# A change to a kernel

A Trainium2 kernel in raw Bass. Each change is traced through the code before it is run; then its result is given, and at the end why.

## The inputs

From the reference program:

~~~python
D_MODEL = 1024
BATCH = 1
SEQ = 512
DEPTH = 1
N_Q_HEADS = 16
N_KV_HEADS = 4
HEAD_DIM = 64
WINDOW = 128
ATTN_BLOCK = 128
ROPE_THETA = 500000.0
ROPE_DIM = HEAD_DIM // 4
HGRN_HEADS = 8
HGRN_DK = 128
HGRN_DV = 128
HGRN_CHUNK = 64
D_FF = 2816
ATTN_WIDTH = N_Q_HEADS * HEAD_DIM
KV_WIDTH = N_KV_HEADS * HEAD_DIM
HGRN_KWIDTH = HGRN_HEADS * HGRN_DK
HGRN_VWIDTH = HGRN_HEADS * HGRN_DV
IN_WIDTHS = (ATTN_WIDTH, KV_WIDTH, KV_WIDTH, HGRN_KWIDTH, HGRN_KWIDTH, HGRN_VWIDTH, HGRN_VWIDTH, D_MODEL, D_MODEL)
D_IN = sum(IN_WIDTHS)
DEEPNORM_ALPHA = (2 * DEPTH) ** 0.25
DEEPNORM_BETA = (8 * DEPTH) ** -0.25
LN_EPS = 1e-5
RMS_EPS = 1e-6
NEG_INF = -1e30
_first_inputs = first_inputs
_narrow_inputs = first_inputs
MIX_WIDTH = D_MODEL // 2
N_BRANCH = 4
EPS = 1e-6
RWKV_HEAD_DIM = 64
RWKV_HEADS = MIX_WIDTH // RWKV_HEAD_DIM
RWKV_DECAY_LORA = 64
RWKV_A_LORA = 64
RWKV_G_LORA = 128
RWKV_DECAY_SCALE = 0.6065306597
RWKV_GN_EPS = 64e-5
GLA_HEADS = 4
GLA_DV = MIX_WIDTH
def setup_inputs(seed=0):
    out = dict(first_inputs(seed))
    for name, value in second_inputs(seed + 1).items():
        if name != "x":
            out[name + "_2"] = value
    for name, value in third_inputs(seed + 2).items():
        if name != "x":
            out[name + "_3"] = value
    return out
def setup_inputs(seed=0):
    import zlib
    import numpy as np
    out = dict(_drawn_inputs(seed))
    spreads = {}
    factors = {'mlstm_i_bias_2': 200.0,
     'gm_ln_g_3': 25.336,
     'gm_ln_b_3': 27.659,
     'gm_b_s_3': 25.994,
     'fox_b_f_3': 46.544,
     'final_norm_g_3': 21.509,
     'ffn_norm_g_3': 3.215,
     'ffn_conv_b_3': 3.1,
     'fox_w_qkvf_3': 8.0,
     'fox_w_o_3': 8.0}
    for name, (base, spread) in spreads.items():
        noise = np.random.default_rng([zlib.crc32(name.encode()), seed]).standard_normal(out[name].shape)
        drawn = base * np.exp(spread * noise) if base else spread * noise
        out[name] = __import__('jax').numpy.asarray(drawn.astype(out[name].dtype))
    for name, factor in factors.items():
        out[name] = (out[name] * factor).astype(out[name].dtype)
    return out
~~~

## The kernel

This version passes the check below. Parts that the changes do not touch are left out, as marked.

~~~python
from contextlib import ExitStack
import math
import numpy as np
import concourse.bass as bass
from concourse import mybir
F32 = mybir.dt.float32
F32R = mybir.dt.float32r
ACT = mybir.ActivationFunctionType
ALU = mybir.AluOpType
AX_X = mybir.AxisListType.X
P = 128
S = 512
# ... lines 13 to 119 left out
    def wait(self, eng, name, r=0):
        eng.wait_ge(self.sem, r * len(self.names) + self.names.index(name) + 1)
# ... lines 122 to 135 left out
    def wait(self, eng, name, r=0):
        eng.wait_ge(self.sem, self.at(name, r))
# ... lines 138 to 167 left out
    def wait(self, eng, k):
        if self.ready:
            sem, count = self.ready
            eng.wait_ge(sem, count(k))
class Ring:
    RAW, SLOTS = 2, 3
    LOADED, READY = 4, 2
    def __init__(self, nc, stack):
# ... lines 176 to 181 left out
        self.rounded, self.parted, self.used = (stack.enter_context(nc.semaphore(f"w_{n}")) for n in ("rounded", "parted", "used"))
# ... lines 183 to 257 left out
class Ahead:
# ... lines 259 to 278 left out
    def tensor_share(self, pe, r, share, shares):
        n = self.per * DT // shares
# ... lines 281 to 293 left out
def windowed(c, name, x, w_d, y, box, qb, kb, vb, sinks, next_inputs, following):
    nc = c.nc
    scale, pairs, units, wide = 0.125, DT, 8, 2 * P
    with Stage(nc, name) as st:
# ... lines 298 to 305 left out
        scored, topped, scaled, maxed, sunk, exped, summed, inverted, normed, transposed, copied, weighed, stored, outed, parted = (
            st.sem(n) for n in ("scored", "topped", "scaled", "maxed", "sunk", "exped", "summed", "inverted", "normed", "transposed",
                                "copied", "weighed", "stored", "outed", "parted"))
# ... lines 309 to 317 left out
        steps = [(n, k) for n in range(len(tiles)) for k in range(DT)]
# ... lines 319 to 352 left out
        with nc.Block() as block:
# ... lines 354 to 357 left out
            def _(pe):
# ... lines 359 to 389 left out
                def weigh(U):
# ... lines 391 to 396 left out
                    if i == 0 and p:
                        pe.wait_ge(stored, p)
# ... lines 399 to 437 left out
            def _(act):
# ... lines 439 to 470 left out
                def store(p):
# ... lines 472 to 474 left out
                    act.activation(out[:, :], o[:, :], ACT.Copy).then_inc(stored, 1)
# ... lines 476 to 496 left out
            def _(dve):
# ... lines 498 to 524 left out
                def split(p):
                    dve.wait_ge(stored, p + 1)
# ... lines 527 to 566 left out
def forgetting(c, name, x, w_d, y, forget, box, following):
    nc = c.nc
    scale, pairs, units = 0.125, DT, 8
    with Stage(nc, name) as st:
# ... lines 571 to 579 left out
        scored, topped, maxed, exped, inverted, normed, transposed, copied, weighed, stored, outed, parted = (
            st.sem(n) for n in ("scored", "topped", "maxed", "exped", "inverted", "normed", "transposed", "copied", "weighed",
                                "stored", "outed", "parted"))
# ... lines 583 to 609 left out
        with nc.Block() as block:
# ... lines 611 to 626 left out
            def _(pe):
# ... lines 628 to 657 left out
                def weigh(U):
# ... lines 659 to 663 left out
                    if i == 0 and p:
                        pe.wait_ge(stored, p)
# ... lines 666 to 703 left out
            def _(act):
# ... lines 705 to 745 left out
                def store(p):
# ... lines 747 to 749 left out
                    act.activation(out[:, :], o[:, :], ACT.Copy).then_inc(stored, 1)
# ... lines 751 to 776 left out
            def _(dve):
# ... lines 778 to 785 left out
                def split(p):
                    dve.wait_ge(stored, p + 1)
# ... lines 788 to 830 left out
    def wait(self, eng, name, r, i=None):
        i = self.per[name] - 1 if i is None else i
        eng.wait_ge(self.sems[name], r * self.per[name] + i + 1)
def rwkv(c, name, x, w_d, up_d, y, lora, keep, kept, spare, gate_d, part_out, pad, following):
    nc = c.nc
    with Stage(nc, name) as st:
# ... lines 837 to 848 left out
        steps = LEVELS - 1
        ev = Events(st, lora_up=1, gates=1, kshifted=1, squared=1, normed=1, decays=1, exps=1, clamped=1, rooted=1, hats=1,
# ... lines 851 to 854 left out
                    centred=1, csquared=1, varied=1, croot=1, scaled=1, affine=1, stored=1)
        ring, gate_left = c.ring, st.sem("gate_left")
        ahead = Ahead(st, c, x, w_d, 4, [pad[:, n, 1:] for n in range(3)], [b[7][:, :]])
        beside = {}
# ... lines 859 to 873 left out
        with nc.Block() as block:
# ... lines 875 to 1005 left out
            def _(act):
# ... lines 1007 to 1016 left out
                def body(p, first, last_round):
                    if not first:
                        ev.wait(act, "stored", p - 1)
# ... lines 1020 to 1075 left out
            def _(dve):
# ... lines 1077 to 1091 left out
                def body(p, first, last_round):
# ... lines 1093 to 1191 left out
                    ev.done(dve.tensor_tensor(y.lo[:, p, :], kn[:, :], y.value[:, p, :], ALU.subtract), "stored")
# ... lines 1193 to 1233 left out
    def tensor(self, pe, after=None):
# ... lines 1235 to 1251 left out
    def scalar(self, act):
        for s, t, p in self.pieces:
            if s + 1 == self.ends[t]:
                self.act_epilogue(act, t)
            self.flow.ring.round(act, s + Ring.SLOTS)
    def vector(self, dve, q):
        for s, t, p in self.pieces:
            if s + 1 == self.ends[t]:
                self.dve_epilogue(dve, q, t)
            self.flow.rest(dve, s + Ring.SLOTS)
# ... lines 1262 to 1270 left out
class SwiGLU(Linear):
    def __init__(self, flow, name, w_d, x, hidden, n, gate, together=1):
        super().__init__(flow, name, [[Piece(part, x, w_d[t, :, part, :], DT) for part in range(2)] for t in range(n)], together)
        self.hidden, self.gate, self.gated = hidden, gate, self.sem("gated")
        hidden.comes(flow.done, self.first)
    def act_epilogue(self, act, t):
        self.wait_made(act, t)
        self.wait_scratch(act, t)
        act.activation(self.gate[:, self.parity(t), :], self.acc(t, 0), ACT.Silu).then_inc(self.gated, 1)
    def dve_epilogue(self, dve, q, t):
        prod = self.gate[:, self.parity(t), :]
        dve.wait_ge(self.gated, t + 1)
# ... lines 1283 to 1285 left out
class ConvGLU(Linear):
    def __init__(self, flow, name, w_d, x, hidden, n, rs, pad, gate, conv, gate_w, gate_b, val_w=None, val_b=None):
        super().__init__(flow, name, [[Piece(part, x, w_d[t, :, part, :], DT) for part in range(2)] for t in range(n)])
        self.hidden, self.rs, self.pad, self.gate, self.conv = hidden, rs, pad, gate, conv
        self.taps = [(gate_w, gate_b, gate)] + ([(val_w, val_b, conv)] if val_w else [])
        self.padded, self.tapped, self.convolved, self.gated = (self.sem(n) for n in ("padded", "tapped", "convolved", "gated"))
# ... lines 1292 to 1301 left out
    def scalar(self, act):
        for s, t, p in self.pieces:
            gate = self.gate[:, self.parity(t), :]
            if p.bank == 0:
                self.tap(act, t, 0)
            else:
                act.wait_ge(self.convolved, t + 1)
                act.activation(gate, gate, ACT.Silu).then_inc(self.gated, 1)
                if len(self.taps) > 1:
                    self.tap(act, t, 1)
            self.flow.ring.round(act, s + Ring.SLOTS)
    def vector(self, dve, q):
        for s, t, p in self.pieces:
# ... lines 1315 to 1331 left out
            if side == 1:
                dve.wait_ge(self.gated, t + 1)
# ... lines 1334 to 1336 left out
class MergeOver(Linear):
    def __init__(self, flow, name, w_d, branch, gates, so_far, pair):
        super().__init__(flow, name, [row_pieces(0, branch, w_d[t], DT) for t in range(DT)])
# ... lines 1340 to 1350 left out
class Centred(Linear):
    def __init__(self, flow, name, w_d, src, kt, x, alpha, total, squares, sq, landed=None):
        super().__init__(flow, name, [row_pieces(0, src, w_d[t], kt) for t in range(DT)])
# ... lines 1354 to 1375 left out
    def __init__(self, flow, name, before, x, rs, small, g, b, pair=None, sq=None):
        self.flow, self.name, self.before, self.x, self.pair, self.rs, self.small = flow, name, before, x, pair, rs, small
# ... lines 1378 to 1386 left out
        f, before, ones = self.flow, self.before, self.flow.c.tab("ones")
# ... lines 1388 to 1400 left out
    def scalar(self, act, q):
        f, x = self.flow, self.x
        act.preload_act_table_set("natural_log_exp_and_others")
        act.wait_ge(self.stated, 1)
        act.activation(self.small[:, :], f.stat[:, 0, :], ACT.Square, scale=1.0 / D).then_inc(self.msq, 1)
        act.wait_ge(self.varied, 1)
        q(act.activation(self.rs[:, :], self.rs[:, :], ACT.Ln))
        act.activation(self.rs[:, :], self.rs[:, :], ACT.Exp, scale=-0.5).then_inc(self.rooted, 1)
        for k in range(DT + 1):
            if k < DT:
                act.wait_ge(self.scaled, k + 1)
                act.activation(x[:, k, :], x[:, k, :], ACT.Identity, scale=self.g(k), bias=self.b(k)).then_inc(self.normed, 1)
            if k:
                act.wait_ge(self.normed, k)
                if self.pair is not None:
                    act.activation(self.pair.hi[:, k - 1, :], x[:, k - 1, :], ACT.Copy).then_inc(self.hid, 1)
                else:
                    if k >= 3:
                        act.wait_ge(self.summed, k - 2)
                    act.activation(self.sq[:, (k - 1) % 2, :], x[:, k - 1, :], ACT.Square).then_inc(self.squared, 1)
    def vector(self, dve, q):
        f, x = self.flow, self.x
        dve.wait_ge(self.stated, 1)
        q(dve.tensor_scalar(self.rs[:, :], f.stat[:, 1, :], 1.0 / D, 1e-5, ALU.mult, ALU.add))
        dve.wait_ge(self.msq, 1)
        dve.tensor_tensor(self.rs[:, :], self.rs[:, :], self.small[:, :], ALU.subtract).then_inc(self.varied, 1)
        ahead, behind = 3, 2
        for k in range(DT + ahead + behind):
            if k < DT:
                dve.scalar_tensor_tensor(x[:, k, :], f.stat[:, 0, :], -1.0 / D, x[:, k, :], ALU.mult, ALU.add).then_inc(self.centred, 1)
            j = k - ahead
            if 0 <= j < DT:
                if j == 0:
                    dve.wait_ge(self.rooted, 1)
                dve.wait_ge(self.centred, j + 1)
                dve.tensor_tensor(x[:, j, :], x[:, j, :], self.rs[:, :], ALU.mult).then_inc(self.scaled, 1)
            if j >= behind and self.pair is not None:
                self.rest(dve, j - behind)
# ... lines 1439 to 1442 left out
class Residual(Linear):
    def __init__(self, flow, name, w_d, src, kt, x, squares, sq, g=None, pair=None, gf=None, squares_f=None, landed=None):
        super().__init__(flow, name, [row_pieces(0, src, w_d[t], kt) for t in range(DT)])
# ... lines 1446 to 1490 left out
    def __init__(self, flow, name, before, squares, rs, count, width=D, bank=0):
        self.flow, self.before, self.squares, self.rs, self.count, self.width = flow, before, squares, rs, count, width
# ... lines 1493 to 1498 left out
    def scalar(self, act, q):
        act.preload_act_table_set("natural_log_exp_and_others")
        act.wait_ge(self.varied, 1)
        q(act.activation(self.rs[:, :], self.rs[:, :], ACT.Ln))
        act.activation(self.rs[:, :], self.rs[:, :], ACT.Exp, scale=-0.5).then_inc(self.rooted, 1)
    def vector(self, dve):
        dve.wait_ge(self.stated, 1)
        dve.tensor_scalar(self.rs[:, :], self.flow.stat[:, self.bank, :], 1.0 / self.width, 1e-6, ALU.mult, ALU.add).then_inc(self.varied, 1)
        dve.wait_ge(self.rooted, 1)
class RootTwice:
    def __init__(self, flow, name, before, r1, rs):
        self.flow, self.before, self.r1, self.rs = flow, before, r1, rs
# ... lines 1511 to 1517 left out
    def scalar(self, act, q):
        act.preload_act_table_set("natural_log_exp_and_others")
        for n, out in enumerate((self.r1, self.rs)):
            act.wait_ge(self.varied, n + 1)
            q(act.activation(out[:, :], out[:, :], ACT.Ln))
            act.activation(out[:, :], out[:, :], ACT.Exp, scale=-0.5).then_inc(self.rooted, 1)
    def vector(self, dve, q):
        f, r1, rs = self.flow, self.r1, self.rs
        dve.wait_ge(self.stated, 1)
        dve.tensor_scalar(r1[:, :], f.stat[:, 0, :], 1.0 / D, 1e-6, ALU.mult, ALU.add).then_inc(self.varied, 1)
        dve.wait_ge(self.rooted, 1)
        q(dve.scalar_tensor_tensor(rs[:, :], f.stat[:, 1, :], 1.0 / D, r1[:, :], ALU.mult, ALU.mult))
        q(dve.tensor_tensor(rs[:, :], rs[:, :], r1[:, :], ALU.mult))
        dve.tensor_scalar(rs[:, :], rs[:, :], 1e-6, None, ALU.add).then_inc(self.varied, 1)
        dve.wait_ge(self.rooted, 2)
        dve.tensor_tensor(rs[:, :], rs[:, :], r1[:, :], ALU.mult).then_inc(self.ready, 1)
        dve.wait_ge(self.ready, 1)
# ... lines 1535 to 1541 left out
    def scalar(self, act):
        for k in range(self.n):
            act.wait_ge(self.scaled, k + 1)
            act.activation(self.pair.hi[:, k, :], self.tmp[:, k % 2, :], ACT.Copy, scale=self.g(k)).then_inc(self.hid, 1)
# ... lines 1546 to 1549 left out
    def vector(self, dve):
        for k in range(self.n):
            if k >= 2:
                self.rest(dve, k - 2)
                dve.wait_ge(self.flow.done, self.first + k - 1)
            dve.tensor_tensor(self.tmp[:, k % 2, :], self.x[:, k, :], self.rs[:, :], ALU.mult).then_inc(self.scaled, 1)
        for k in range(max(0, self.n - 2), self.n):
            self.rest(dve, k)
class Scaled(Linear):
    def __init__(self, flow, name, w_d, x, n, out, rs=None, tmp=None, func=None, together=1):
        super().__init__(flow, name, [row_pieces(0, x, w_d[t], DT) for t in range(n)], together)
# ... lines 1561 to 1574 left out
class Inputs(Linear):
    def __init__(self, flow, name, sources, x, outs, biases=None, together=1):
        super().__init__(flow, name, [row_pieces(0, x, source, DT) for source in sources], together)
# ... lines 1578 to 1591 left out
    def scalar(self, act, k):
        act.wait_ge(self.landed[k // 2], 16)
        act.activation(self.pair.hi[:, k, :], self.x[:, k, :], ACT.Copy).then_inc(self.hid, 1)
    def vector(self, dve, k):
        dve.wait_ge(self.hid, k + 1)
        dve.tensor_tensor(self.pair.lo[:, k, :], self.x[:, k, :], self.pair.value[:, k, :], ALU.subtract).then_inc(self.parted, 1)
# ... lines 1598 to 1626 left out
    def tensor(self, pe, after=None):
# ... lines 1628 to 1645 left out
    def scalar(self, act):
        f = self.flow
        act.wait_ge(self.placed, 1)
        for r in range(self.CHUNKS):
            for j in range(self.PIECES):
                s = self.s0 + self.PIECES * r + j
                if j == self.PIECES - 1:
                    for t in range(TT):
                        if t < TT - 1:
                            act.wait_ge(self.made, (TT - 1) * r + t + 1)
                        else:
                            act.wait_ge(f.ring.used, s + 1)
                        act.activation(self.v[:, TT * r:TT * (r + 1), t, :], self.acc(r, t).rearrange("p (m f) -> p m f", m=TT),
                                       ACT.Gelu_apprx_tanh, scale=self.column[:, t, :]).then_inc(self.gelued, 1)
                f.ring.round(act, s + Ring.SLOTS)
    def vector(self, dve):
        f = self.flow
        for r in range(self.CHUNKS):
            for j in range(self.PIECES):
                if j == self.PIECES - 1:
                    for t in range(TT):
                        dve.wait_ge(self.gelued, TT * r + t + 1)
                        dve.bn_stats(self.rows[:, t, 6 * r:6 * r + 6], self.v[:, TT * r:TT * (r + 1), t, :]).then_inc(f.done, 1)
                f.rest(dve, self.s0 + self.PIECES * r + j + Ring.SLOTS)
class Gate:
    GROUPS, PER = 8, 2
    def __init__(self, flow, name, v, rows, u, ws, bs, wsum, shift, mean, rstd, mixed, pair):
# ... lines 1673 to 1685 left out
        self.landed, self.varied, self.rooted, self.ready, self.masked, self.summed, self.made, self.gated, self.hid = (
            st.sem(f"{name}_{n}") for n in
            ("landed", "varied", "rooted", "ready", "masked", "summed", "made", "gated", "hid"))
# ... lines 1689 to 1720 left out
    def scalar(self, act, q):
        act.preload_act_table_set("natural_log_exp_and_others")
        act.wait_ge(self.varied, 1)
        q(act.activation(self.rstd[:, :, :], self.rstd[:, :, :], ACT.Ln))
        act.activation(self.rstd[:, :, :], self.rstd[:, :, :], ACT.Exp, scale=-0.5).then_inc(self.rooted, 1)
        for m in range(self.n):
            act.wait_ge(self.gated, m + 1)
            act.activation(self.pair.hi[:, m, :], self.mixed[:, m % 2, :], ACT.Copy).then_inc(self.hid, 1)
# ... lines 1729 to 1732 left out
    def vector(self, dve, q):
# ... lines 1734 to 1744 left out
        for m in range(self.n):
# ... lines 1746 to 1754 left out
            dve.tensor_tensor(mixed, self.u[:, m, :], mixed, ALU.mult).then_inc(self.gated, 1)
# ... lines 1756 to 1762 left out
    def scalar(self, act):
        for k in range(self.n):
            if k >= 3:
                act.wait_ge(self.summed, k - 2)
            act.activation(self.sq[:, k % 2, :] if k else self.squares[:, :], self.x[:, k, :], ACT.Square).then_inc(self.squared, 1)
    def vector(self, dve):
        for k in range(1, self.n):
            dve.wait_ge(self.squared, k + 1)
            if k >= 2:
                dve.wait_ge(self.summed, k - 1)
            dve.tensor_tensor(self.squares[:, :], self.squares[:, :], self.sq[:, k % 2, :], ALU.add).then_inc(self.summed, 1)
class ForgetRows(Linear):
    def __init__(self, flow, name, w_d, x, out, row, neg, bias):
        super().__init__(flow, name, [row_pieces(0, x, w_d, DT)])
# ... lines 1777 to 1801 left out
class Side:
# ... lines 1803 to 1838 left out
    def gated(self, x, y, kt, tiles, out, so_far):
# ... lines 1840 to 1862 left out
    def scalar(self, act, n):
        for s in range(self.at_act, min(self.at_act + n, len(self.pieces))):
            kind, _, _, _, out, bias = self.pieces[s]
            bank = self.banks[s % 2]
            if kind != "sum":
                act.wait_ge(self.ring.used, self.base + s + 1)
            if kind == "input":
                act.activation(out, bank, ACT.Copy if bias is None else ACT.Identity,
                               bias=0.0 if bias is None else bias).then_inc(self.moved, 1)
            elif kind == "gate":
                gate, gathered = out
                if gathered > 0:
                    act.wait_ge(self.gathered, gathered)
                act.activation(gate, bank, ACT.Sigmoid, bias=bias).then_inc(self.moved, 1)
            self.round(act, s + Ring.SLOTS)
        self.at_act = min(self.at_act + n, len(self.pieces))
    def vector(self, dve, q, n):
        for s in range(self.at_dve, min(self.at_dve + n, len(self.pieces))):
            kind, _, _, _, out, _ = self.pieces[s]
            if kind == "sum":
                gate, gate_here, to, so_far = out
                dve.wait_ge(self.ring.used, self.base + s + 1)
                dve.wait_ge(*gate_here)
                if so_far is None:
                    dve.tensor_tensor(to, gate, self.banks[s % 2], ALU.mult).then_inc(self.gathered, 1)
                else:
                    q(dve.tensor_tensor(gate, gate, self.banks[s % 2], ALU.mult))
                    dve.tensor_tensor(to, so_far, gate, ALU.add).then_inc(self.gathered, 1)
            self.rest(dve, s + Ring.SLOTS)
        self.at_dve = min(self.at_dve + n, len(self.pieces))
# ... lines 1893 to 1895 left out
def evenly(n, shares, i):
    return n * (i + 1) // shares - n * i // shares
class Branch:
    HEADS = 4
    def __init__(self, side, name, low, y):
        self.side, self.c, self.name, self.low, self.y = side, side.c, name, low, y
        self.inputs, self.beside = [], []
# ... lines 1903 to 1934 left out
    def scalar(self, act, q, b):
        c, pre, u = self.c, self.pre, self.u
        act.activation(pre[:, 0, :], self.low[:, 0, :], ACT.Identity, bias=c.col("lane_b", 0)).then_inc(self.biased, 1)
        act.activation(pre[:, 2, :], self.low[:, 0, :], ACT.Identity, bias=c.col("lane_b", 2)).then_inc(self.biased, 1)
        act.wait_ge(self.moved, 1)
        act.activation(pre[:, 1, :], b[0][:, :], ACT.Identity, bias=c.col("lane_b", 1)).then_inc(self.biased, 1)
        act.wait_ge(self.biased, 3)
        act.preload_act_table_set("natural_log_exp_and_others")
        q(act.activation(u[:, :, :], pre[:, 1:3, :], ACT.Abs))
        q(act.activation(u[:, :, :], u[:, :, :], ACT.Exp, scale=-1.0))
        act.activation(u[:, :, :], u[:, :, :], ACT.Ln, bias=1.0).then_inc(self.soft, 1)
        act.activation(self.rate[:, :], c.col("lane_b", 3), ACT.Exp).then_inc(self.rated, 1)
    def vector(self, dve, q):
        pre, u, one = self.pre, self.u, self.one
        q(dve.memset(one, 1.0))
        q(pick_row(dve, self.c, self.end[:, :], P - 1))
        dve.wait_ge(self.biased, 3)
        dve.wait_ge(self.soft, 1)
        dve.wait_ge(self.rated, 1)
        q(dve.scalar_tensor_tensor(pre[:, 2, :], pre[:, 2, :], 0.0, u[:, 1, :], ALU.max, ALU.add))
        q(dve.tensor_scalar(u[:, 1, :], pre[:, 2, :], self.rate[:, 0:1], -1.0, ALU.mult, ALU.mult))
        q(dve.scalar_tensor_tensor(pre[:, 1, :], pre[:, 1, :], 0.0, u[:, 0, :], ALU.min, ALU.subtract))
        for t in range(TT):
            q.free(dve.tensor_tensor_scan(self.cs[:, tile_cols(t)], one[:, 0:P], u[:, 1, tile_cols(t)], 0.0, ALU.mult, ALU.add))
        q(dve.tensor_tensor_scan(u[:, 0, :], one, pre[:, 1, :], 0.0, ALU.mult, ALU.add))
        dve.tensor_tensor(pre[:, 0, :], pre[:, 0, :], u[:, 0, :], ALU.subtract).then_inc(self.laned, 1)
        dve.wait_ge(self.laned, 1)
        dve.tensor_tensor_scan(self.top, one, pre[:, 0, :], 0.0, ALU.mult, ALU.max).then_inc(self.laned, 1)
        dve.wait_ge(self.laned, 2)
        dve.tensor_tensor(self.floor, u[:, 0, :], self.top, ALU.add).then_inc(self.laned, 1)
    def vector_columns(self, dve, q, b):
        by_tile = "p (t f) -> p t f"
        dve.wait_ge(self.turned, 1)
        q.free(dve.tensor_copy(self.a_col[:, :, :], b[0][:, :].rearrange(by_tile, t=TT)[:, :, self.ML]))
        q.free(dve.tensor_copy(self.dt_col[:, :, :], b[1][:, :].rearrange(by_tile, t=TT)[:, :, self.SD]))
        dve.tensor_scalar(self.decay[:, 0, :, :], b[2][:, :].rearrange(by_tile, t=TT)[:, :, self.SD], -1.0, None,
                          ALU.mult).then_inc(self.columned, 1)
    def vector_decays(self, dve, q, b):
        decay = self.decay
        dve.wait_ge(self.ended, 1)
        q(dve.tensor_copy(self.ends[:, :, :], b[3][:, 0:TT * 8].rearrange("p (t h) -> p t h", t=TT)))
        for d in range(1, TT):
            dve.wait_ge(self.columned, 1)
            last = dve.tensor_tensor(decay[:, d, 0:TT - d, :], decay[:, d - 1, 0:TT - d, :], self.ends[:, d - 1:TT - 1, :],
                                     ALU.subtract)
            if d < TT - 1:
                q(last)
        last.then_inc(self.decayed, 1)
class Chunked(Branch):
    def __init__(self, side, name, low, y, sb, inbox, norm_g):
        super().__init__(side, name, low, y)
        self.box, self.norm_g = inbox, norm_g
        self.q_, self.f_, self.og, self.g, self.u, self.qd, self.kinv, self.kend, self.eg = (
            sb(n, [P, S]) for n in ("q", "f", "og", "g", "u", "qd", "kinv", "kend", "eg"))
        self.v, self.a, self.kt, self.state = sb("v", [P, TT, P]), sb("a", [P, TT, P]), sb("kt", [P, 2, TT, P]), sb("state", [P, NC, P])
        self.zeroed, self.masked = self.sem("zeroed"), self.sem("masked")
        names = "activated gated logged summed decays folded scored kcopied updated states mixed squared meaned rooted stored"
        if self.TOGETHER == 1:
            self.steps = Steps(self.sem("steps"), names)
            y.comes(self.steps.sem, 0, len(self.steps.names))
        else:
            self.steps = HalfSteps(self.sem("steps"), names, "logged summed decays folded")
            y.comes_at(self.steps.sem, lambda k: self.steps.at("stored", k))
    def stops(self, h, n):
        some = [21 * min(n, 56) // 56] + [7 * min(n, 56) // 56] * 3
        return some + [n - sum(some)]
# ... lines 2001 to 2007 stand in the diff
        early = 2 if h + 1 < self.HEADS or n > 5 else 1
        return early, early, 0, n - 2 * early
    def tensor(self, pe, b):
        c, side, steps = self.c, self.side, self.steps
        box, qd, kinv, kend, kt, v, a, state = self.box, self.qd, self.kinv, self.kend, self.kt, self.v, self.a, self.state
        for h in range(self.HEADS):
            n = self.steps_beside(h)
            stops = self.stops(h, n)
            beside = lambda i: side.tensor(pe, stops[i])
            rows, leads = self.rows(h), h % self.TOGETHER == 0
            if leads:
                self.rise(pe, b, h)
            beside(0)
            if leads:
                steps.wait(pe, "folded", h)
            else:
                steps.wait(pe, "stored", h - 1)
            for t in range(TT):
                pe.matmul(b[3][:, tile_cols(t)], kinv[rows, tile_cols(t)], qd[rows, tile_cols(t)], start=True, stop=True)
            if leads:
                for t in range(TT):
                    pe.transpose(b[4][:, tile_cols(t)], kend[:, tile_cols(t)], c.tab("ident"))
            if not leads:
                side.here(pe, self.inputs[h][0])
            for t in range(TT):
                last = pe.transpose(b[5][:, tile_cols(t)], box[2][:, tile_cols(t)], c.tab("ident"))
            steps.done(last, "scored")
            beside(1)
            steps.wait(pe, "kcopied", h)
            for m in range(NC - 1):
                last = pe.matmul(b[m // 4][rows, tile_cols(m % 4)], kt[:, m % 2, m // 2, rows], v[:, m // 2, :], start=True, stop=True)
            steps.done(last, "updated")
            pe.wait_ge(self.masked, h + 1)
            for t in range(TT):
                pe.matmul(b[2][:, tile_cols(t)], v[:, t, :], a[:, t, :], start=t == 0, stop=False, skip_group_check=True)
            beside(2)
            steps.wait(pe, "states", h)
            for m in range(1, NC):
                cols = slice(m * CHUNK, (m + 1) * CHUNK)
                last = pe.matmul(b[2][:, cols], state[rows, m, :], qd[rows, cols], start=False, stop=m == NC - 1, skip_group_check=True)
            steps.done(last, "mixed")
            beside(3)
            steps.wait(pe, "squared", h)
            steps.done(pe.matmul(b[3][:, :], c.tab("ones"), self.u[:, :], start=True, stop=True), "meaned")
            beside(4)
    def scalar(self, act, q, b):
        c, side, steps = self.c, self.side, self.steps
        g, u, f_, eg, kt, v = self.g, self.u, self.f_, self.eg, self.kt, self.v
        by_tile = "p (t f) -> p t f"
        act.wait_ge(self.zeroed, 1)
# ... lines 2058 to 2064 stand in the diff
            self.activate(act, q, b, h)
            if steps.stands("logged", h):
                steps.wait(act, "gated", h)
                steps.done(act.activation(g[:, :], f_[:, :], self.LOG), "logged")
                steps.wait(act, "summed", h)
                q(act.activation(u[:, :], g[:, :], ACT.Exp, scale=-self.RATE))
                steps.done(act.activation(eg[:, :], g[:, :], ACT.Exp, scale=self.RATE), "decays")
            share(0)
            steps.wait(act, "scored", h)
            done = act.activation(v[:, :, :], b[5][:, :].rearrange(by_tile, t=TT), ACT.Copy)
            if steps.stands("folded", h):
                q(done)
                for half in range(2):
                    rows = slice(64 * half, 64 * half + 64)
                    done = act.activation(kt[rows, half, :, :], b[4][rows, :].rearrange(by_tile, t=TT), ACT.Copy)
                    if half == 0:
                        q(done)
            steps.done(done, "kcopied")
            share(1)
            steps.wait(act, "mixed", h)
            steps.done(act.activation(u[:, :], b[2][:, :], ACT.Square), "squared")
            share(2)
            steps.wait(act, "meaned", h)
            q(act.activation(g[:, :], b[3][:, :], ACT.Copy, scale=1.0 / P, bias=1e-6))
            q(act.activation(g[:, :], g[:, :], ACT.Ln))
            steps.done(act.activation(g[:, :], g[:, :], ACT.Exp, scale=-0.5), "rooted")
            share(3)
    def zero(self, dve):
        dve.memset(self.kt[:, :, :, :], 0.0).then_inc(self.zeroed, 1)
    def vector(self, dve, q, b, then=None):
        c, side, steps, y = self.c, self.side, self.steps, self.y
        box, og, g, u, f_, q_, eg, kinv, kend, qd = (self.box, self.og, self.g, self.u, self.f_, self.q_, self.eg, self.kinv,
                                                     self.kend, self.qd)
        a, state = self.a, self.state
# ... lines 2099 to 2105 stand in the diff
                self.prepare(dve, q, h)
            steps.done(dve.tensor_tensor(og[:, :], og[:, :], box[3], ALU.mult), "gated")
            if leads:
                steps.wait(dve, "logged", h)
                steps.done(dve.tensor_tensor_scan(g[:, :], c.tab("restart"), g[:, :], 0.0, ALU.mult, ALU.add), "summed")
                steps.wait(dve, "decays", h)
                q(dve.tensor_tensor(qd[:, :], q_[:, :], eg[:, :], ALU.mult))
                q(dve.tensor_tensor(kinv[:, :], kinv[:, :], u[:, :], ALU.mult))
                chunked = "p (n t) -> p n t"
                ends = eg[:, :].rearrange(chunked, n=NC)[:, :, CHUNK - 1:CHUNK].broadcast_to([P, NC, CHUNK])
                steps.done(dve.tensor_tensor(kend[:, :].rearrange(chunked, n=NC), kinv[:, :].rearrange(chunked, n=NC),
                                             ends, ALU.mult), "folded")
            share(0)
            steps.wait(dve, "scored", h)
            mask = c.tab("causal_chunk").rearrange("p (o t) -> p o t", o=1).broadcast_to([P, TT, P])
            dve.tensor_tensor(a[:, :, :], b[3][:, :].rearrange("p (t f) -> p t f", t=TT), mask, ALU.mult).then_inc(self.masked, 1)
            steps.wait(dve, "updated", h)
            q(dve.tensor_copy(state[rows, 1, :], b[0][rows, 0:P]))
            for n in range(1, NC - 1):
                last = dve.scalar_tensor_tensor(state[rows, n + 1, :], state[rows, n, :], eg[rows, (n + 1) * CHUNK - 1:(n + 1) * CHUNK],
                                                b[n // 4][rows, tile_cols(n % 4)], ALU.mult, ALU.add)
                if n < NC - 2:
                    q(last)
            steps.done(last, "states")
            share(1)
            share(2)
            if then and h == self.HEADS - 1:
                then.start(dve, q)
            steps.wait(dve, "rooted", h)
            q(dve.scalar_tensor_tensor(g[:, :], g[:, :], self.norm_g, og[:, :], ALU.mult, ALU.mult))
            q(dve.tensor_tensor(g[:, :], g[:, :], b[2][:, :], ALU.mult))
            q(dve.tensor_copy(y.hi[:, h, :], g[:, :]))
            steps.done(dve.tensor_tensor(y.lo[:, h, :], g[:, :], y.value[:, h, :], ALU.subtract), "stored")
            share(3)
class Gla(Chunked):
    LOG, RATE, TOGETHER = ACT.Copy, 1.0 / 16, 2
    def __init__(self, side, name, low, y, sb, inbox, unopened):
        self.pre, self.fup = sb("pre", [P, S]), sb("fup", [P, 2, P])
# ... lines 2144 to 2154 stand in the diff
    def rise(self, pe, b, h):
        if h == 0:
            pe.wait_ge(self.fup_landed, 16)
        else:
            self.steps.wait(pe, "kcopied", h - 1)
        pe.matmul(b[5][:, :], self.fup[:, h // 2, :], self.low[:, :], start=True, stop=True).then_inc(self.risen, 1)
    def activate(self, act, q, b, h):
        if h % 2 == 0:
            act.wait_ge(self.risen, h // 2 + 1)
            q(act.activation(self.pre[:, :], b[5][:, :], ACT.Identity, bias=self.c.col("gla_fb", h // 2)))
        last = act.activation(self.og[:, :], self.box[3], ACT.Sigmoid)
        if h % 2:
# ... lines 2167 to 2173 stand in the diff
            self.steps.done(log_sigmoid_act(act, q, self.u[:, :], self.pre[:, :]), "activated")
    def prepare(self, dve, q, h):
        q(dve.scalar_tensor_tensor(self.f_[:, :], self.pre[:, :], 0.0, self.u[:, :], ALU.min, ALU.subtract))
        self.side.here(dve, self.inputs[h][-1])
        q(dve.tensor_scalar(self.q_[:, :], self.box[0], 0.125, None, ALU.mult))
        q(dve.tensor_copy(self.kinv[:, :], self.box[1]))
class Hgrn(Chunked):
    HEADS, LOG, RATE = 8, ACT.Ln, 1.0
    def __init__(self, side, name, y, sb, inbox):
        super().__init__(side, name, None, y, sb, inbox, side.c.col("hg_ng"))
# ... lines 2184 to 2189 stand in the diff
    def vector_first(self, dve, q):
        lb = self.c.col("hg_lb", 0, 16)
        dve.tensor_tensor(self.olb[:, :], lb[:, 0:8], lb[:, 8:16], ALU.subtract).then_inc(self.lower, 1)
        dve.wait_ge(self.lower, 2)
        q(dve.tensor_scalar(self.olb[:, :], self.lbc[:, :], -1.0, 1.0, ALU.mult, ALU.add))
    def activate(self, act, q, b, h):
        q.free(act.activation(self.og[:, :], self.box[3], ACT.Sigmoid))
        q.free(act.activation(self.q_[:, :], self.box[0], ACT.Sigmoid))
        self.steps.done(act.activation(self.f_[:, :], self.box[1], ACT.Sigmoid), "activated")
        act.preload_act_table_set("natural_log_exp_and_others")
    def prepare(self, dve, q, h):
        q(dve.tensor_scalar(self.f_[:, :], self.f_[:, :], self.olb[:, h:h + 1], self.lbc[:, h:h + 1], ALU.mult, ALU.add))
        q(dve.tensor_scalar(self.kinv[:, :], self.f_[:, :], -1.0, 1.0, ALU.mult, ALU.add))
        q(dve.tensor_tensor(self.q_[:, :], self.q_[:, :], self.box[0], ALU.mult))
class Mlstm(Branch):
    def __init__(self, side, lanes, name, low, y, sb, pad, inbox):
        super().__init__(side, name, low, y)
        self.lanes, self.pad, self.box = lanes, pad, inbox
        self.pick, self.qk, self.v, self.og = sb("pick", [P, P]), sb("qk", [P, 2, S]), sb("v", [P, TT, P]), sb("og", [P, S])
        self.u, self.em, self.hh, self.top = (sb(n, [P, S]) for n in ("u", "em", "hh", "top"))
        self.e = sb("e", [P, TT, S])
        self.picked, self.convolved, self.activated, self.vturned, self.v_ready, self.weighted, self.rowed, self.given = (
            self.sem(n) for n in ("picked", "convolved", "activated", "vturned", "v_ready", "weighted", "rowed", "given"))
        self.steps = Steps(self.sem("steps"), "topped exps scored mixed absden divided squared meaned rooted")
        y.comes(self.given, 0)
    def tensor(self, pe, b):
        c, side, steps, qk, v, e, lanes = self.c, self.side, self.steps, self.qk, self.v, self.e, self.lanes
        for h in range(self.HEADS):
            n = self.steps_beside(h)
            beside = lambda some: side.tensor(pe, some)
            pe.wait_ge(self.picked, h + 1)
            if h:
                steps.wait(pe, "divided", h - 1)
            for m, row in enumerate((lanes.top, lanes.floor)):
                last = pe.matmul(b[4 + m][:, :], self.pick[:, :], row, start=True, stop=True)
            last.then_inc(self.rowed, 1)
            beside(4)
# ... lines 2227 to 2250 left out
    def scalar(self, act, q, b, before):
        c, side, steps, lanes = self.c, self.side, self.steps, self.lanes
        box, og, u, top, em, e, v, hh = self.box, self.og, self.u, self.top, self.em, self.e, self.v, self.hh
        for h in range(self.HEADS):
# ... lines 2255 to 2259 left out
            else:
                before.steps.wait(act, "stored", before.HEADS - 1)
# ... lines 2262 to 2286 left out
            if h % 2 and h < self.HEADS - 1:
# ... lines 2288 to 2297 left out
    def vector(self, dve, q, b, then):
        c, side, steps, y = self.c, self.side, self.steps, self.y
# ... lines 2300 to 2302 left out
        for h in range(self.HEADS):
# ... lines 2304 to 2306 left out
            if h < self.HEADS - 1:
# ... lines 2308 to 2313 left out
            if h % 2 and h < self.HEADS - 1:
# ... lines 2315 to 2320 left out
            if h % 2 and h < self.HEADS - 1:
# ... lines 2322 to 2327 left out
            if h == self.HEADS - 1:
                then.start(dve, q)
            side.vector(dve, q, self.beside[h][1] - self.beside[h][0] - 2)
class Ssd(Branch):
    def __init__(self, side, lanes, name, low, y, sb, pad, box):
        super().__init__(side, name, low, y)
# ... lines 2334 to 2338 left out
        self.steps = Steps(self.sem("steps"), "rows turned mixed stored")
# ... lines 2340 to 2344 left out
    def tensor(self, pe, b):
        c, side, steps, conv, e, xz, lanes = self.c, self.side, self.steps, self.conv, self.e, self.xz, self.lanes
        for i in range(self.HEADS):
# ... lines 2348 to 2350 left out
            if i:
                steps.wait(pe, "stored", i - 1)
# ... lines 2353 to 2377 left out
    def scalar(self, act, q, b, before):
        side, steps, cs, e, lanes = self.side, self.steps, self.cs, self.e, self.lanes
        for i in range(self.HEADS):
            first, end = self.beside[i]
            if i == 0:
                act.wait_ge(before.given, before.HEADS)
                self.activate(act, q, i)
            act.preload_act_table_set("natural_log_exp_and_others")
            steps.wait(act, "rows", i)
            for h in range(2):
                head = 2 * i + h
                act.wait_ge(self.masked, head + 1)
                for j in range(TT):
                    for to in range(j, TT):
                        at = slice((to - j) * P, (to - j + 1) * P)
                        last = act.activation(e[j][:, h, at], cs[:, h, tile_cols(j)] if to == j else b[4 + h][:, tile_cols(to)],
                                              ACT.Exp, bias=lanes.decay[:, to - j, j, head:head + 1])
                    last.then_inc(self.expd, 1)
            if i < self.HEADS - 1:
                side.scalar(act, len(self.inputs[i + 1]))
                self.activate(act, q, i + 1)
                side.scalar(act, end - first - len(self.inputs[i + 1]))
            else:
                side.scalar(act, end - first)
# ... lines 2402 to 2418 left out
    def vector(self, dve, q, b):
        c, side, steps, conv, cs, e, xz, lanes = self.c, self.side, self.steps, self.conv, self.cs, self.e, self.xz, self.lanes
        tiles = "p (t f) -> p t f"
        mask = c.tab("mask_after")[:, 0:P].rearrange("p (o t) -> p o t", o=1).broadcast_to([P, TT, P])
        for i in range(self.HEADS):
# ... lines 2424 to 2428 left out
            if i < self.HEADS - 1:
# ... lines 2430 to 2437 left out
            ahead = len(self.inputs[i + 1]) if i < self.HEADS - 1 else 0
# ... lines 2439 to 2444 left out
            steps.done(dve.tensor_tensor(self.y[:, i, :], x, self.z[:, i % 2, :], ALU.mult), "stored")
            side.vector(dve, q, end - first - ahead)
class MergeLast(Linear):
    def __init__(self, flow, name, w_d, branch, kt, gates, so_far, pair, last):
        super().__init__(flow, name, [[Piece(0, branch, w_d[t, :, D:D + kt * P], kt)] for t in range(DT)])
# ... lines 2450 to 2462 left out
def branches(nc, c, a, xn, y_0, y_1, y_2, y_s, part, low, gates, inbox_a, inbox_b, following):
    with Stage(nc, "br") as st:
        b = [st.ps(f"b{i}", [P, S]) for i in range(8)]
        side = Side(c, st, [b[6][:, :], b[7][:, :]], on_pool=True)
        achain, dchain = st.sem("achain"), st.sem("dchain")
        def place(name, make):
            with ExitStack() as s:
                return make(lambda n, shape: room(nc, s, f"{name}_{n}", shape, F32))
        box = [inbox_a[:, m * S:(m + 1) * S] for m in range(4)]
        pad_m = inbox_b[:, 0:2 * (S + 3)].rearrange("p (m t) -> p m t", m=2)
        box_m = [inbox_b[:, 2 * (S + 3) + m * S:2 * (S + 3) + (m + 1) * S] for m in range(2)]
        pad_s = inbox_a[:, 0:3 * (S + 3)].rearrange("p (m t) -> p m t", m=3)
        box_s = inbox_a[:, 3 * (S + 3):3 * (S + 3) + S]
        lanes = Lanes(st, c, low, st.sb, place)
        gla = place("gla", lambda sb: Gla(side, "gla", low[:, 0, :], y_1, sb, box, part))
        ml = place("ml", lambda sb: Mlstm(side, lanes, "ml", low[:, 0, :], y_2, sb, pad_m, box_m))
        sd = place("sd", lambda sb: Ssd(side, lanes, "sd", low[:, 0, :], y_s, sb, pad_s, box_s))
        lanes.scratch(inbox_b[:, 0:3 * S].rearrange("p (n t) -> p n t", n=3), y_s[:, 0:2, :], y_s[:, 2, :])
        st.sb("held", [P, 17 * S])
        side.allocate()
        def ask(branch, h):
            pair, own = {gla: (a["gla_qk"], a["gla_w"]), ml: (a["ml_qk"], a["ml_w"]), sd: (a["sd_bc"], a["sd_w"])}[branch]
            pair_outs, own_outs = {gla: (box[0:2], box[2:4]), ml: ([pad_m[:, n, 3:] for n in range(2)], box_m),
                                   sd: ([pad_s[:, n, 3:] for n in (1, 2)], [pad_s[:, 0, 3:], box_s])}[branch]
            both = [pair[h // 2, :, m, :] for m in range(2)] if h % 2 == 0 else []
            each = [own[h, :, m, :] for m in range(2)]
            outs = pair_outs if h % 2 == 0 else []
            if branch is sd:
                sd.ask(xn, each + both, own_outs + outs)
            else:
                branch.ask(xn, both + each, outs + own_outs)
        def give(branch, h):
            for t in given.get((branch, h), []):
                side.sigmoid(xn, a["mg2_w"][t, 3, :, 0:D], gates[t])
        order = [(branch, h) for branch in (gla, ml, sd) for h in range(4)]
        ask(gla, 0)
        first = len(side.pieces)
        given = {(gla, 0): [3], (gla, 2): [0], (sd, 0): [1], (sd, 1): [2], (sd, 2): [4], (sd, 3): [5]}
        for n, (branch, h) in enumerate(order):
# ... lines 2502 to 2508 stand in the diff
                ask(*order[n + 1])
            if nth:
                give(branch, h)
                side.gated(xn, y, 4, [(t, a["mg2_w"][t, nth]) for t in (2 * h, 2 * h + 1)], part, part)
            branch.beside.append((at, len(side.pieces)))
        c.ring.follow(following)
        with nc.Block() as block:
            @block.sync
            def _(sp):
                gla.sync(sp, a["gla_fup"])
                c.ring.load_from(sp, c.ring.base)
            @block.tensor
            def _(pe):
                lanes.tensor_move(pe, b)
                side.tensor(pe, first * DT)
                lanes.tensor_turn(pe, b)
                lanes.tensor_ends(pe, b)
                gla.tensor(pe, b)
                ml.tensor(pe, b)
                sd.tensor(pe, b)
            @block.gpsimd
            def _(pool):
                c.ring.parts(pool)
            @block.scalar
            def _(act):
                q = InOrder(act, achain)
                side.scalar(act, 1)
                lanes.scalar(act, q, b)
                side.scalar(act, first - 1)
                gla.scalar(act, q, b)
                ml.scalar(act, q, b, gla)
                sd.scalar(act, q, b, ml)
            @block.vector
            def _(dve):
                q = InOrder(dve, dchain)
                gla.zero(dve)
                side.vector(dve, q, 1)
# ... lines 2546 to 2557 left out
        side = Side(c, st, [b[6][:, :], b[7][:, :]], on_pool=True)
# ... lines 2559 to 2854 left out
def last_ffn(c, a, x, xn, y, hidden, w, rs, out_d):
    nc = c.nc
    with Stage(nc, "s4") as st:
        f = Flow(c, st)
        finished, stored = st.sem("finished"), st.sem("stored")
# ... lines 2860 to 2867 left out
        with nc.Block() as block:
            @block.sync
            def _(sp):
                c.ring.load_from(sp, c.ring.base)
                for k in range(DT):
                    sp.wait_ge(finished, k + 1)
                    sp.dma_start(out_d[:, k, :], x[:, k, :]).then_inc(stored, 16)
                sp.wait_ge(stored, 16 * DT)
# ... lines 2876 to 3127 left out
~~~

## The check

Each version is built for the chip and then run in the instruction-level simulator with its race detector on. The run must end, and the outputs must be finite and agree with the reference within bounds. A version can fail by a data race, a semaphore race, a deadlock, NaN or inf, wrong values, a read of memory that it has not written, or a refusal by the build. The simulator fills memory that was never written with NaN and refuses most reads of bytes that still belong to an earlier tile.

## Change 1, to the kernel above

~~~diff
--- before.py
+++ after.py
@@ -2001,7 +2001,7 @@
     TOGETHER = 1
     def rows(self, h):
         return slice(0, P) if self.TOGETHER == 1 else slice(64 * (h % 2), 64 * (h % 2) + 64)
-    def lead(self):
+    def lead(self, h):
         return 0
     def shares(self, h):
         n = self.beside[h][1] - self.beside[h][0]
@@ -2058,7 +2058,7 @@
         for h in range(self.HEADS):
             first, last = self.beside[h]
             share = lambda i: side.scalar(act, self.shares(h)[i])
-            side.scalar(act, self.lead())
+            side.scalar(act, self.lead(h))
             side.here(act, self.inputs[h][-1])
             if h:
                 steps.wait(act, "stored", h - 1)
@@ -2099,7 +2099,7 @@
         for h in range(self.HEADS):
             first, last_ = self.beside[h]
             share = lambda i: side.vector(dve, q, self.shares(h)[i])
-            side.vector(dve, q, self.lead())
+            side.vector(dve, q, self.lead(h))
             steps.wait(dve, "activated", h)
             leads, rows = steps.stands("logged", h), self.rows(h)
             if leads:
@@ -2144,11 +2144,11 @@
         super().__init__(side, name, low, y, sb, inbox, side.c.col("gla_ng"))
         self.fup_landed, self.risen, self.opened, self.unopened = self.sem("fup_landed"), self.sem("risen"), self.sem("opened"), unopened
     def stops(self, h, n):
-        return [8, 8, 8, 4, n - 28] if h % 2 else [20, 4, 4, 0, n - 28]
-    def lead(self):
-        return 2
+        return [8, 8, 8, 4, n - 28] if h % 2 else [28, 4, 4, 0, n - 36]
+    def lead(self, h):
+        return 0 if h % 2 else 4
     def shares(self, h):
-        n = self.beside[h][1] - self.beside[h][0] - 2
+        n = self.beside[h][1] - self.beside[h][0] - self.lead(h)
         return (0, 2, 0, n - 2) if h % 2 else (1, 1, 0, n - 2)
     def sync(self, sp, fup_d):
         sp.dma_start(self.fup[:, :, :], fup_d.rearrange("h p f -> p h f")).then_inc(self.fup_landed, 16)
@@ -2167,7 +2167,7 @@
             self.steps.done(last, "activated")
         else:
             q.free(last)
-        for t in (2 * h, 2 * h + 1):
+        for t in range(2 * h, 2 * h + 4) if h % 2 == 0 else ():
             act.activation(self.unopened[:, t, :], self.unopened[:, t, :], ACT.Sigmoid).then_inc(self.opened, 1)
         act.preload_act_table_set("natural_log_exp_and_others")
         if h % 2 == 0:
@@ -2184,6 +2184,12 @@
         self.lbc, self.olb, self.lower = sb("lbc", [P, 8]), sb("olb", [P, 8]), self.sem("lower")
     def rise(self, pe, b, h):
         pass
+    def stops(self, h, n):
+        return super().stops(h, n) if h < self.HEADS - 1 else [16, 8, 8, 0, n - 32]
+    def shares(self, h):
+        if h < self.HEADS - 1:
+            return super().shares(h)
+        return 2, 1, 0, self.beside[h][1] - self.beside[h][0] - 3
     def scalar_first(self, act):
         act.wait_ge(self.lower, 1)
         act.activation(self.lbc[:, :], self.olb[:, :], ACT.Sigmoid).then_inc(self.lower, 1)
@@ -2502,7 +2508,7 @@
             at = len(side.pieces)
             nth, y = {gla: (0, y_0), ml: (1, y_1), sd: (2, y_2)}[branch]
             if not nth:
-                for t in (2 * h, 2 * h + 1):
+                for t in range(2 * h, 2 * h + 4) if h % 2 == 0 else ():
                     side.sum_in_gate(y, a["mg2_w"][t, nth, :, D:D + 4 * P], 4, part[:, t, :], (gla.opened, t + 1))
                 give(branch, h)
             if n + 1 < len(order):
~~~

### Trace

1. The hunks in order.
 - `Chunked.lead` takes `h`, still returning 0. No buffer.
 - `Chunked.scalar` and `Chunked.vector` call `self.lead(h)`. This sets the count of side pieces handled before `activate` on ScalarE and before the "activated" wait on VectorE.
 - `Gla.stops`, even heads: `[28, 4, 4, 0, n - 36]` instead of `[20, 4, 4, 0, n - 28]`. Side matmuls on banks b6 and b7.
 - `Gla.lead`: 4 on even heads, 0 on odd (was 2). `Gla.shares` subtracts `lead(h)`.
 - `Gla.activate`: even heads apply Sigmoid to four tiles `unopened[:, t]` (`part`), odd heads to none. Semaphore `opened`.
 - `Hgrn`: new `stops` and `shares` for the last head.
 - `branches`: even gla heads enqueue four `sum_in_gate` pieces, odd heads none, each waiting `(gla.opened, t + 1)`.

2. Signatures. Both callers in `Chunked` pass `h`. `Gla` overrides with `h`, and `Hgrn` inherits 0. No printed caller uses the old form.

3. Tile indices. h=0 gives t=0..3, h=2 gives t=4..7, so all eight tiles of `part` are covered once. `opened` rises 1..8 in t order on one engine, and the queued pieces ask for 1..8. The odd-head range is `()`, a legal empty loop. The numbering agrees.

4. Step counts. A sum has kt=4, so 4 steps; a gate or an input has 8. The `first * DT` in `side.tensor(pe, first * DT)` confirms that the argument counts steps.
 - h=0: four sums (16), gate `given[(gla, 0)] = [3]` (8), two inputs for head 1 (16): n=40, stops 28,4,4,0,4.
 - h=1: four inputs for head 2 (32): 8,8,8,4,4.
 - h=2: 40, as h=0, with gate 0.
 - h=3: four inputs for (ml, 0), 32: 8,8,8,4,4.
 No entry is negative and every total matches.

5. Piece counts. h=0 has 7 pieces: lead 4, n=3, shares (1,1,0,1). h=1 has 4: lead 0, shares (0,2,0,2). Head 2 is like 0 and head 3 like 1. All pieces are handled.

6. Who can move during the lead of h=0? Call the four sums A0..A3, side pieces at..at+3. They alternate over two banks, `[b[6][:, :], b[7][:, :]]`, through `self.banks[s % 2]`, so A2 lands in A0's bank and A3 in A1's. A sum's bank is read only by VectorE:
 `dve.wait_ge(self.ring.used, self.base + s + 1)`
 `dve.wait_ge(*gate_here)`
 `dve.tensor_tensor(to, gate, self.banks[s % 2], ALU.mult).then_inc(self.gathered, 1)`
 For A0, `gate_here` is `(gla.opened, 1)`. TensorE may start A2 only after that read, because a PSUM bank under a pending read must not be overwritten. The wait itself sits in the omitted `Side.tensor`.

7. When does `opened` reach 1? Its only printed increment is in `Gla.activate`:
 `act.activation(self.unopened[:, t, :], ...Sigmoid).then_inc(self.opened, 1)`.
 ScalarE program order in `Chunked.scalar` is `side.scalar(act, self.lead(h))`, then `side.here(...)`, then `self.activate(...)`. The Trainium skill says ScalarE is strict FIFO, so no Sigmoid on `part` can run before the lead's four pieces are past.

8. What does the lead make ScalarE wait for? For kind "sum" the `ring.used` wait is skipped, and the only work is `self.round(act, s + Ring.SLOTS)`. With `SLOTS = 3`, piece s+3 is rounded into the slot piece s occupied, since (s+3) mod 3 = s mod 3. That overwrite is legal only after TensorE has consumed piece s, used >= base+s+1. The body of `round` is omitted. This reading follows from the name, the constant 3, and its position after piece s in every `scalar` loop printed.

9. The old count by hand, lead 2. ScalarE rounds at+3 after A0 is consumed and at+4 after A1 is consumed. Both sums go into banks whose previous pieces were the two last inputs of head 0, drained by ScalarE through `moved` in `side.scalar(act, first - 1)` or earlier. TensorE can run A0 and A1 with `opened` still 0. ScalarE leaves the lead, reaches `activate`, raises `opened` to 2, and VectorE drains both banks. So 2 equals the number of banks.

10. The new count by hand, lead 4.
 - s=at: waits for A0 consumed. Passes.
 - s=at+1: waits for A1 consumed. Passes.
 - s=at+2: rounds at+5 into A2's slot, waits for A2 consumed. A2 needs A0's bank drained.
 - VectorE at A0: `ring.used` is met, then it stops on `opened >= 1`.
 - `opened` is 0, because the Sigmoid is behind ScalarE's wait of the third bullet.
 The cycle is: ScalarE round at+5 -> TensorE A2 -> VectorE sum A0 -> `opened` -> ScalarE `activate`. Could another engine break it? GpSimd runs only `c.ring.parts(pool)` and cannot touch PSUM, and sync only loads. Neither increments `opened`.

11. Could TensorE avoid A2? Before the "folded" wait it runs `rise`, then `beside(0)` with 28 steps, which includes all four sums. It stops in A2. If it ran none of them, ScalarE's wait for A2 would hold just the same. `rise(pe, b, 0)` waits only on `fup_landed`, which the sync DMA provides, so the cycle is reached every time.

12. Could `round` be free of the slot wait because `on_pool=True`? The printed lines put only `c.ring.parts(pool)` on GpSimd, while `side.scalar` keeps calling `self.round`, so ScalarE still appears to do the rounding. A round at+5 that ignored A2 would overwrite a stationary slot TensorE has yet to read. The omitted lines 183 to 257 and 1840 to 1862 hold the exact wait, so some doubt remains.

13. Odd heads, lead 0, h=1. TensorE runs input 1 in `beside(0)` and input 2 in `beside(1)`. Input 3, in `beside(2)`, needs the first bank moved; ScalarE does that in `share(1)`, after "kcopied" and before its "mixed" wait, and that share does not depend on input 3. This order closes without a cycle.

14. `Hgrn` last head: stops sum to n, and shares sum to the piece count. The first 16 steps fill two banks, which `share(0)` drains with 2, and the later 8 and 8 follow shares of 2 and 1. Its piece list is in omitted lines, so n >= 32 cannot be confirmed here.

15. Weighing. Indices, totals and new operands are sound. The fault is the even-head lead of 4 over two banks, where draining a sum needs a Sigmoid queued behind the lead. It holds on every schedule, at head 0 of gla. The forecast is a deadlock, with the unseen body of `round` as the remaining uncertainty.

Verdict before the run: it deadlocks (chance of passing: 12 in 100).

### Result

The version failed with a semaphore race.

~~~text
SemaphoreRace: PE (I-15255) increments semaphore 114:br_gla_steps from 17 to 18 and is not ordered after DVE (I-18197)'s wait for it >= 16, which can be met by Activation (I-17698) (incremented it to 16) and also by this update: on hardware the wait may pass after either.
~~~

## Trying a fix

The message is about gla head 1. Head 0 makes 15 steps; head 1 skips four, so "activated" is 16 (Activation), "gated" 17 (DVE) and "scored" 18 (PE). On odd heads PE waits on `steps` before "scored" only for "stored" of the head before, 15 on head 1. Its "scored" increment is therefore unordered with Activation's 16 and could satisfy DVE's wait in its place. Before the change, DVE's lead of 2 drained sums after waiting for `opened` 3 and 4, raised behind "activated", so its wait likely found 16 already there. Returning lead 0 on odd heads, with their sums moved away, removed that cover. PE must follow the 16 before it increments. Waiting for "activated" in place of "stored" supplies this for heads 1 and 3, and Activation's own "stored" wait keeps the old order.

~~~diff
--- before.py
+++ after.py
@@ -2022,5 +2022,5 @@
                 steps.wait(pe, "folded", h)
             else:
-                steps.wait(pe, "stored", h - 1)
+                steps.wait(pe, "activated", h)
             for t in range(TT):
                 pe.matmul(b[3][:, tile_cols(t)], kinv[rows, tile_cols(t)], qd[rows, tile_cols(t)], start=True, stop=True)
~~~

PE's "scored" now follows the increment to 16 that DVE's wait counts, on both odd heads. "gated" may still come before or after it, but every later wait needs both. Activation reaches "activated" with head 0's pieces only, all issued by PE before the new wait, so no cycle appears. Space is unchanged. The remaining risk is a second fault in the new last-head `Hgrn` split, or in left-out side code, hidden by this message. Chance of passing: 82 in 100.

The patched version passed the check.

The patched version passed the check, and it was not run on a chip. The patch cures the fault: on both odd heads "scored" now follows the "activated" increment that DVE's wait counts. The number 16 is head 1's only, and on head 3 the pieces handled before "activated" are head 2's. "PE must follow the 16" was too strict, since an order after DVE's wait would also do. It gives up the overlap of TensorE's matmuls and transposes there with ScalarE's activation, and keeps all of change 1. That head 1 skips four steps rests on the left-out body of `HalfSteps`; the message's 16 and 18 fit it. The new `Hgrn` split was not tested alone.

## Why change 1 failed

Rule: for a wait for at least a count, an increment that the wait did not count is safe when it is ordered after that wait, and also when it is ordered after the increments that the wait counted. It races only when it is ordered after neither.

A chip could be harmed (not run): the Trainium skill, in "Trainium Architecture — The Big Picture", says that engines synchronize only through semaphores. If PE's increment came first, DVE's wait would pass on it, and `og` could be multiplied by `box[3]` before its Sigmoid. Which engine would arrive first is not shown.

The trace in hindsight. Step 10 went wrong: "ScalarE round at+5 -> TensorE A2 -> VectorE sum A0 -> `opened` -> ScalarE `activate`". It assumed that `round` waits for the piece three earlier, which step 8 took from a name, a constant and its place in the loops, and that TensorE's A2 waits for A0's bank to be drained, whose wait step 6 placed in the omitted `Side.tensor`. Step 12 noted doubt about the first; the printed code does not show which link is missing. The run reached head 1's count 18, so head 0's lead of 4 does not block. The patched version keeps that lead and does not deadlock. Step 15's naming of the even-head lead of 4 as the fault and its "on every schedule" are false, as is step 11's claim that the cycle is "reached every time".

Step 13 traced odd heads for banks only, and no step numbered `steps`. Printed code was enough to raise the question, though the bodies of `HalfSteps.at` and `Side.here` are left out: `steps.wait(pe, "stored", h - 1)` beside ScalarE's wait for the same count, two increments following, and VectorE waiting for the first. Step 3 checked that `opened` still counted 1 to 8, but not what its wait had also ordered on heads 1 and 3.

To carry over. When work is moved out of some loop trips, list the waits that leave with it and recheck every counted wait on a semaphore shared by several engines: where each increment adds 1, each increment that the wait does not count needs an order after that wait or after the increments it counts, unless the counted increments are themselves ordered before the wait, so that it is already met.
